# A change to a kernel

A Trainium2 kernel in raw Bass. Each change is traced through the code before it is run; then its result is given, and at the end why.

## The inputs

From the reference program:

~~~python
D_MODEL = 1024
BATCH = 1
SEQ = 512
DEPTH = 1
CHUNK = 128
N_SGU_GROUPS = 8
SGU_WIDTH = D_MODEL
SGU_GROUP_DIM = SGU_WIDTH // N_SGU_GROUPS
N_HEADS = 8
HEAD_DIM = 128
ATTN_WIDTH = N_HEADS * HEAD_DIM
Q_BLOCK = 128
D_FF = -(-8 * D_MODEL // (3 * 256)) * 256
EPS = 1e-6
_IN_SIZES = (SGU_WIDTH, SGU_WIDTH, ATTN_WIDTH, ATTN_WIDTH, ATTN_WIDTH, D_MODEL, D_MODEL, N_HEADS)
IN_WIDTH = sum(_IN_SIZES)
IN_SPLITS = tuple(int(s) for s in np.cumsum(_IN_SIZES)[:-1])
SC_WIDTH = D_MODEL // 4
SC_GROUPS = 4
SC_KERNEL = 3
SB_HEAD_DIM = 64
SB_HEADS = (D_MODEL // 4) // SB_HEAD_DIM
SB_WIDTH = SB_HEADS * SB_HEAD_DIM
SB_BLOCK = 128
SSM_INNER = D_MODEL // 2
SSM_HEAD_DIM = 64
SSM_HEADS = SSM_INNER // SSM_HEAD_DIM
SSM_GROUPS = 2
SSM_STATE = 64
SSM_CONV = 4
SSM_CHUNK = 256
SSM_CONV_DIM = SSM_INNER + 2 * SSM_GROUPS * SSM_STATE
N_BRANCH = 3
FFN_HIDDEN = -(-8 * D_MODEL // (3 * 256)) * 256
NORM_EPS = 1e-6
N_MOD = 6
IN_PROJ = sum(PROJ_SIZES)
def setup_inputs(seed=0):
    out = dict(first_inputs(seed))
    for name, value in second_inputs(seed + 1).items():
        if name != "x":
            out[name + "_2"] = value
    return out
def setup_inputs(seed=0):
    import zlib
    import numpy as np
    out = dict(_drawn_inputs(seed))
    spreads = {}
    factors = {'g_post_mix_2': 3.342,
     'g_pre_ffn_2': 2.841,
     'g_post_ffn_2': 3.59,
     'ssm_conv_b_2': 8.0,
     'ssm_a_log_2': 4.113,
     'ssm_d_2': 7.059,
     'ssm_norm_w_2': 8.0}
    for name, (base, spread) in spreads.items():
        noise = np.random.default_rng([zlib.crc32(name.encode()), seed]).standard_normal(out[name].shape)
        drawn = base * np.exp(spread * noise) if base else spread * noise
        out[name] = __import__('jax').numpy.asarray(drawn.astype(out[name].dtype))
    for name, factor in factors.items():
        out[name] = (out[name] * factor).astype(out[name].dtype)
    return out
~~~

## The kernel

This version passes the check below. Parts that the changes do not touch are left out, as marked.

~~~python
from contextlib import ExitStack
import numpy as np
import concourse.bass as bass
from concourse import mybir
F32 = mybir.dt.float32
F32R = mybir.dt.float32r
ALU = mybir.AluOpType
ACT = mybir.ActivationFunctionType
AX_X = mybir.AxisListType.X
P = 128
TOK = 512
NT = TOK // P
D = 1024
KD = D // P
# ... lines 15 to 17 left out
EPS = 1e-6
# ... lines 19 to 73 left out
def build(nc, a, out):
    with ExitStack() as ctx:
# ... lines 76 to 155 left out
        m2_lo = at("m2_lo", A + 56, [P, KD, TOK], F32R)
        sig = at("sig", A + 72, [P, 6, TOK])
        m2_tmp = at("m2_tmp", A + 84, [P, 2, TOK])
        M = 184
        ident_r = at("ident", M, [P, P], F32R)
        ident = ident_r[:].bitcast(F32)
        ones = at("ones", M + 0.5, [P, P])
        mask_qk = at("mask_qk", M + 1, [P, P], F32R)
        mask_st = at("mask_st", M + 1.5, [P, P], F32R)
        mask_strict = at("mask_strict", M + 2, [P, P], F32R)
        one_st = at("one_st", M + 2.5, [P, P])
        ones_r = at("ones_r", M + 3, [P, P], F32R)
        neg_suffix = at("neg_suffix", M + 3.5, [P, P], F32R)
        neg_ones = at("neg_ones", M + 4, [P, P], F32R)
        gain_row = at("gain_row", M + 4.5, [P, D])
        mod_acc = at("mod_acc", M + 8.5, [P, 2, 512])
        mod_raw = at("mod_raw", M + 12.5, [P, 2, 512])
        mod_hi = at("mod_hi", M + 12.5, [P, 2, 512], F32R)
        mod_lo = at("mod_lo", M + 8.5, [P, 2, 512], F32R)
        c_masked = at("c_masked", M + 12.5, [P, 2, TOK])
        xw_hi = at("xw_hi", M + 8.5, [P, NT - 1, TOK], F32R)
        bt_hi = at("bt_hi", M + 14.5, [P, NT - 1, 2, P], F32R)
        bt_lo = at("bt_lo", M + 17.5, [P, NT - 1, 2, P], F32R)
        to_end = at("to_end", M + 12.5, [HEADS, TOK - P])
        from_start = at("from_start", M + 14.5, [HEADS, TOK - P])
        states_hi = [state_hi_1] + [at(f"state_hi_{c}", M + 8.5 + 2 * (c - 2), [P, 256], F32R) for c in (2, 3)]
        states_lo = [state_lo_1] + [at(f"state_lo_{c}", M + 9.5 + 2 * (c - 2), [P, 256], F32R) for c in (2, 3)]
        states = [None] + [at(f"state_{c}", M + 9.5 + 2 * (c - 2), [P, 256]) for c in (2, 3)]
        v_hi = at("v_hi", M + 16.5, [P, 2, NT, P], F32R)
        row_a = at("row_a", M + 16.5, [HEADS, TOK])
        row_b = at("row_b", M + 18.5, [HEADS, TOK])
        silu_t = at("silu_t", M + 16.5, [P, 2, TOK])
        S0 = M + 20.5
        places = [S0]
        def small(name, n, dt=F32, parts=P):
            t = at(name, places[0], [parts, n], dt)
            places[0] += (n * 4 + 31) // 32 * 32 / KB
            return t
        wf = small("wf", 64)
        wf_both = small("wf_both", 40 * KD, F32R)
        wf2 = small("wf2", 64)
        gain_1 = small("gain_1", KD)
        gain_2 = small("gain_2", KD)
        gain_3 = small("gain_3", KD)
        gain_4 = small("gain_4", KD)
        sgu_g = small("sgu_g", KD)
        bias_f = small("bias_f", 1)
        bias_dt = small("bias_dt", 1)
        a_log = small("a_log", 1)
        a_neg = small("a_neg", 1)
        c_col = small("c_col", KD)
        c_silu = small("c_silu", KD)
        mod_sum = small("mod_sum", KD)
        shift_col = [small(f"shift{n}", KD) for n in (1, 2)]
        conv_w = small("conv_w", 6 * CONV_K)
        conv_b = small("conv_b", 6)
        short_w = small("short_w", 2 * SHORT_K)
        d_col = small("d_col", 4)
        norm_w = small("norm_w", 4)
        head_sel = small("head_sel", HEADS, F32R)
        start_sel = small("start_sel", HEADS, F32R)
        group_sel = small("group_sel", 2)
        quad_sel = small("quad_sel", 4)
        power = small("power", 1)
        w_col, whole_col, whole = (at(name, places[0] + kb, [P, n]) for name, kb, n in (
            ("w_col", 0, (NT - 1) * HEADS), ("whole_col", 3 / 32, 8), ("whole", 4 / 32, 8)))
        bn6 = small("bn6", NT * 2 * 6)
        mean_var = small("mean_var", NT * 2)
# ... lines 224 to 229 stand in the diff
        ms_ssm = small("ms_ssm", 2 * NT)
        rr_ssm = small("rr_ssm", 2 * NT)
        dt_col = small("dt_col", NT * HEADS)
        nacs_col = small("nacs_col", NT * HEADS)
        assert base + places[0] * KB <= 229344, places
        bank = ctx.enter_context(nc.psum_tensor("bank", [P, 8, 512], F32))
        def sems(*names):
            return [sem(n) for n in names]
        raw_in = sems("raw_in0", "raw_in1")
        raw_first, hi_first, lo_first = sems("raw_first", "hi_first", "lo_first")
        hi_done, lo_done = sems("hi_done", "lo_done")
        acc_full, mid_used = sems("acc_full", "mid_used")
        emptied = sems(*(f"emptied{b}" for b in range(4)))
        dve_chain, act_chain, pool_chain = sems("dve_chain", "act_chain", "pool_chain")
        consts, small_in, small_2_in, gain_1_in = sems("consts", "small_in", "small_2_in", "gain_1_in")
        x_again, wf_split = sems("x_again", "wf_split")
        x_loaded = sems(*(f"x_loaded{t}" for t in range(NT + 2)))
# ... lines 247 to 253 stand in the diff
        masked_ready = sem("masked_ready")
        mod_hi_done, mod_lo_done = sems("mod_hi_done", "mod_lo_done")
        z2_read = sem("z2_read")
        row_mm, row_lin, row_ln, row_ready, rows_turned, cols_ready = sems(
            "row_mm", "row_lin", "row_ln", "row_ready", "rows_turned", "cols_ready")
        rows_split = sem("rows_split")
        score_ready, score_added, max_ready, prob_ready, prob_scaled = sems(
            "score_ready", "score_added", "max_ready", "prob_ready", "prob_scaled")
        c_spread, c_kept = sems("c_spread", "c_kept")
        pt_ready, pt_hi_done, pt_lo_done, pv_done, head_out, gated_b = sems(
            "pt_ready", "pt_hi_done", "pt_lo_done", "pv_done", "head_out", "gated_b")
        v_hi_done, v_lo_done, b_sp_in = sems("v_hi_done", "v_lo_done", "b_sp_in")
        wsp_tr, wsp_done, v_normed, sgu_ready = sems("wsp_tr", "wsp_done", "v_normed", "sgu_ready")
        merged, merged_hi, merged_lo = sems("merged", "merged_hi", "merged_lo")
        act_hi_done, act_lo_done = sems("act_hi_done", "act_lo_done")
        pads_zero, conv_even, conv_odd, silu_x, z_silu = sems("pads_zero", "conv_even", "conv_odd", "silu_x", "z_silu")
        qk_hi_done = sem("qk_hi_done")
        z2_ready, ln_done, sp_ready, e_ready, att_ready, att_lo_done, v2_hi_done, av_done = sems(
            "z2_ready", "ln_done", "sp_ready", "e_ready", "att_ready", "att_lo_done", "v2_hi_done", "av_done")
        sp_full, sp_hi_done = sems("sp_full", "sp_hi_done")
        sb_summed, sb_hi_done, sb_lo_done = sems("sb_summed", "sb_hi_done", "sb_lo_done")
        short_done, sc_hi_done, sc_lo_done = sems("short_done", "sc_hi_done", "sc_lo_done")
        xs_turned, xs_done, xs_hi_done, xs_lo_done, cb_ready, cb_done = sems(
            "xs_turned", "xs_done", "xs_hi_done", "xs_lo_done", "cb_ready", "cb_done")
        xw_done, xw_hi_done, xw_lo_done, b_zero, b_turned, b_hi_done, b_lo_done = sems(
            "xw_done", "xw_hi_done", "xw_lo_done", "b_zero", "b_turned", "b_hi_done", "b_lo_done")
        c_sel_done = sem("c_sel_done")
        row_apart, row_exp, row_w_ready, c_row_ready, c_ready2, c_hi_done, c_lo_done = sems(
            "row_apart", "row_exp", "row_w_ready", "c_row_ready", "c_ready2", "c_hi_done", "c_lo_done")
        states_in, state_ready, state_hi_done, state_lo_done = sems("states_in", "state_ready", "state_hi_done", "state_lo_done")
        dec_ready, dec_done, g_ready, g_hi_done, g_lo_done, ys_done, y_head = sems(
            "dec_ready", "dec_done", "g_ready", "g_hi_done", "g_lo_done", "ys_done", "y_head")
        y_gated, sq_done, ss_ready, ms2_ready, rr_ready = sems("y_gated", "sq_done", "ss_ready", "ms2_ready", "rr_ready")
        rr_diags, rr_spread = sems("rr_diags", "rr_spread")
        y_normed, ssm_hi_done, ssm_lo_done = sems("y_normed", "ssm_hi_done", "ssm_lo_done")
        m2_ready, m2_hi_done, m2_lo_done = sems("m2_ready", "m2_hi_done", "m2_lo_done")
        def wait(eng, s, value):
            if not isinstance(value, int) or value > 0:
                eng.wait_ge(s, value)
        def wait_used(eng, n, pace=STILL):
            if n < 0:
                assert pace is STILL
                return
            kind, value = UNITS[n]["used"]
            if kind == "full":
                wait(eng, acc_full, value + pace.by(4 * pace.rounds))
            else:
                wait(eng, mid_used, value + pace.by(pace.mids))
        def wait_full(eng, n, b, pace=STILL):
            wait(eng, acc_full, UNITS[n]["full"] + b + 1 + pace.by(4 * pace.rounds))
        def wait_emptied(eng, n, b, pace=STILL):
            u = UNITS[n]
            wait(eng, emptied[2 * u["half"] + b], u["round"] + 1 + pace.by(pace.rounds))
        def ktiles(t, k, width):
            return t[:, :].rearrange("p (k c) -> p k c", c=width)[:, 0:k, :]
        class Chain:
            def __init__(self, eng, s):
                self.eng, self.sem, self.count, self.turn, self.each = eng, s, 0, None, 0
            def then(self, ins):
                self.count += 1
                ins.then_inc(self.sem, 1)
                self.wait()
            def wait(self):
                v = self.count if self.turn is None else self.count + self.turn * self.each
                self.eng.wait_ge(self.sem, v)
            def enter(self, turn, each):
                self.turn, self.each, self.first = turn, each, self.count
            def leave(self, turns):
                assert self.count - self.first == self.each
                self.count, self.turn = self.first + turns * self.each, None
        n_q, n_k, n_va, n_g, n_vs, n_u = (FIRST[s] for s in ("q", "k", "va", "gates", "vs", "u"))
        n_out, n_up, n_dn = FIRST["out"], FIRST["up"], FIRST["down"]
        n_qk2, n_v2, n_x, n_z, n_sc = (FIRST[s] for s in ("sbqk", "sbv", "xbc", "z", "sc"))
        n_mg, n_out2, n_up2, n_dn2 = FIRST["merge"], FIRST["out2"], FIRST["up2"], FIRST["down2"]
        WIDTH = [TOK - P * j for j in range(NT)]
        START = [sum(WIDTH[:j]) for j in range(NT)]
        ATT_TASKS = [(h, i) for h in range(HEADS) for i in range(NT)]
        SB_TASKS = [(h, j) for h in range(SB_HEADS) for j in reversed(range(NT))]
        SSD_HEADS = [0, 4, 1, 5, 2, 6, 3, 7]
        SSD_PAIRS = [0, 2, 1, 3]
        PAIR_DONE = [3, 4, 7, 8]
        CHUNKS = [slice(P * j, P * j + P) for j in range(NT)]
        SB_SUMS = (9, 13, 15)
        SB_QUARTERS = [range(5 * s // 4, 5 * (s + 1) // 4) for s in range(len(SB_TASKS))]
        MOD_PAIRS = [(0, 1), (2, 3), (6, 7), (8, 9), (4, 5), (10, 11)]
        DVE_STEPS = "m0 m1 x0 x1 n0 n1 a0 a1 h0 h1 h2 m2 h3 h4 h5 m3 h6 h7 x2 b0 x3 n2 n3 b1 g0 g1 g2 g3 g4 g5 g6 g7"
        ACT_STEPS = "q0 q1 s0 s1 n0 a0 n1 a1 h0 h1 h2 q2 h3 h4 h5 q3 h6 h7 b0 b1 s2 s3 n2 n3 g0 g1 g2 g3 g4 g5 g6 g7"
        POOL_STEPS = "p0 p1 r0 r1 p2 p3 r2 r3"
# ... lines 342 to 349 stand in the diff
        def strips(ap):
            return ap.rearrange("p (s n) -> p s n", n=256)
        def x_part(t, half):
            k = 4 * (t % 2) + 2 * half
            return x_res[:, k:k + 2, 256 * (t // 2):256 * (t // 2) + 256]
        def y_part(k, t, half):
            if k == 1:
                return y_strips[:, 2 * t:2 * t + 2, 256:512] if half == 0 else strips(y_second[:, t, :])
            return strips((y_down if k == 3 else y_out)[:, t, HALVES[half]])
        def token_half(g):
            return slice(256 * g, 256 * g + 256)
        def turned_b(cols):
            return bank[:, 4, 0:TOK - P].rearrange("p (c n) -> p c n", n=P)[:, :, cols]
        def c_bank(q):
            return 4 + (3 * q) % 2
        def dec_bank(i):
            return 4 + (3 * (i // 2) + i % 2 + 1) % 2
        def score_parts(tasks):
            return 2 * tasks - (tasks + NT - 1) // NT if tasks > 0 else tasks
        def c_row(h):
            return gates[:, KD + h, :]
        def att_cols(task):
            o = 384 * (task % 2)
            return slice(o, o + WIDTH[SB_TASKS[task][1]])
        def pt_blocks(t, i):
            return t[:, P * i:P * i + PT_STEP * (i + 1)].rearrange("p (j n) -> p j n", n=PT_STEP)[:, :, 0:P]
        def pt_row(t, j):
            return t[:, PT_STEP * j + P * j:PT_STEP * j + TOK]
        UPPER, LOWER = slice(0, SSM_HD), slice(SSM_HD, P)
        def sb_rows(h):
            return slice(SSM_HD * (h % 2), SSM_HD * (h % 2) + SSM_HD)
        def turned(k, g):
            return bank[:, 4 + k % 4, 256 * (k // 4):256 * (k // 4) + 256]
        WARM = 32
        POST_UNIT = [n_out + 3, n_dn + 11, n_out2 + 3, n_dn2 + 11]
        SMALL, SMALL_2 = 9, 14
        wf_hi, wf_lo = ktiles(wf_both, KD, 40)[:, :, 0:8], ktiles(wf_both, KD, 40)[:, :, 32:40]
        wf_raw, wf2_raw = ktiles(wf, KD, 8), ktiles(wf2, KD, 8)
        block = ctx.enter_context(nc.Block())
        @block.sync
        def _(sp):
            def kview(name):
                return a[name][0].rearrange("(k p) n -> p k n", p=P)
            w_in, w_in2 = kview("w_in"), kview("w_in_2")
            def free(n, pace=STILL):
                wait(sp, lo_done, n - 1 + pace.by(pace.units))
            def load(n, dst, src):
                sp.dma_start(dst, src).then_inc(raw_in[UNITS[n]["slot"]], 16)
            def load_f(n, w, col, pace=STILL):
                free(n, pace)
                r = ktiles(raw[UNITS[n]["slot"]], 8, 256)
                for k in (0, 4):
                    load(n, r[:, k:k + 4, :], w[:, k:k + 4, bass.ds(col, 256)])
            def load_t(n, w, k0, col, pace):
                free(n, pace)
                kt = UNITS[n]["kt"]
                r = ktiles(raw[UNITS[n]["slot"]], kt, 512)
                for k in (0, kt // 2):
                    load(n, r[:, k:k + kt // 2, :], w[:, k0 + k:k0 + k + kt // 2, bass.ds(col, 512)])
            def stream_f(n0, w, col0, turns):
                with sp.Fori(0, turns) as i:
                    for j in range(2):
                        load_f(n0 + j, w, 512 * i + (col0 + 256 * j), pair_pace(i))
            def stream_t(n0, w, col0):
                with sp.Fori(0, 2) as c:
                    for j in range(2):
                        load_t(n0 + j, w, 4 * j, 512 * c + col0, chunk_pace(c))
            def stream_up(n0, wg, wu, up_col):
# ... lines 418 to 461 left out
            def next_gain(name, k):
                wait_emptied(sp, POST_UNIT[k - 1], 3)
                sp.dma_start(gain_row[:], a[name][0].partition_broadcast(P)).then_inc(gain_in, 16)
# ... lines 465 to 519 left out
            for t in range(NT):
                for half, cols in enumerate(HALVES):
                    sp.wait_ge(x_added, 8 * 3 + 2 * t + half + 1)
                    sp.dma_start(strips(out_v[t][:, cols]), x_part(t, half)).then_inc(stored, 16)
            sp.wait_ge(stored, 32 * NT)
        @block.gpsimd
        def _(gp):
            chain = Chain(gp, pool_chain)
            then = chain.then
            def triangle(t, keep, fill, step, mult, op):
                then(gp.memset(mod_acc[:, 0, 0:P], keep))
                return gp.affine_select(out=t[:], in_=mod_acc[:, 0, 0:P], compare_op=op, fill=fill, base=0,
                                        pattern=[[step, P]], channel_multiplier=mult)
            def root(sq, t, ready):
                total = sq[:, t:t + 1]
                then(gp.tensor_scalar(total, total, sq[:, NT + t:NT + t + 1], EPS, ALU.add, ALU.add))
                gp.tensor_tensor(inv_rms[:, t:t + 1], total, power[:], ALU.pow).then_inc(ready, 1)
# ... lines 537 to 542 left out
            for t, keep, fill, step, mult, op in (
# ... lines 544 to 548 left out
                then(triangle(t, keep, fill, step, mult, op))
# ... lines 550 to 561 left out
            def post_norm(k):
                for what, t in steps(POOL_LAST if k == 3 else POOL_STEPS):
                    if what == "p":
                        gp.wait_ge(y_squared, 8 * k + NT + t + 1)
                        root(sq_y, t, y_root)
# ... lines 567 to 570 left out
            def mod_pair(pair):
                for which, chunk in enumerate(MOD_PAIRS[pair]):
# ... lines 573 to 578 left out
                    for k in range(KD):
                        s, step = k % 2, KD * m + k
                        for ahead in ([0, 1] if k == 0 else [k + 1] if k + 1 < KD else []):
                            gp.dma_start(mod_raw[:, ahead % 2, :], mod_w[ahead, :, col:col + 512]).then_inc(mod_w_in[ahead % 2], 16)
                        gp.wait_ge(mod_w_in[s], 16 * (step // 2 + 1))
# ... lines 584 to 605 left out
            for t in range(NT):
                gp.wait_ge(var_ready, t + 1)
                var = mean_var[:, 2 * t + 1:2 * t + 2]
                then(gp.tensor_scalar(var, var, EPS, None, ALU.add))
                gp.tensor_tensor(inv_rms[:, t:t + 1], var, power[:], ALU.pow).then_inc(ln_root, 1)
# ... lines 611 to 629 left out
                        ins.then_inc(conv_odd, 1)
                        gp.wait_ge(conv_odd, c // 2 + 1)
            gp.wait_ge(rows_turned, 1)
            gp.wait_ge(rows_split, 3)
            for t in (bt_hi, bt_lo):
                ins = gp.memset(t[:].bitcast(F32), 0.0)
            ins.then_inc(b_zero, 1)
            for n, c in enumerate(SSD_PAIRS):
                gp.wait_ge(y_gated, n + 1)
                sq = z_t[:, c, :]
                ins = gp.tensor_tensor(sq, y_ssm[:, c, :], y_ssm[:, c, :], ALU.mult)
                if n > 1:
                    then(ins)
                    gp.tensor_tensor(z_t[:, c - 1, :], z_t[:, c - 1, :], sq, ALU.add).then_inc(sq_done, 1)
            gp.wait_ge(ms2_ready, 1)
            gp.tensor_tensor(rr_ssm[:], ms_ssm[:], power[:, 0:1].to_broadcast([P, 2 * NT]), ALU.pow).then_inc(rr_ready, 1)
            def mod_lo_part(pair):
                gp.wait_ge(mod_hi_done, pair - 3)
                gp.tensor_tensor(mod_lo[:], mod_acc[:], mod_hi[:].bitcast(F32), ALU.subtract).then_inc(mod_lo_done, 1)
            mod_pair(4)
            mod_lo_part(4)
            post_norm(2)
            mod_pair(5)
            mod_lo_part(5)
            post_norm(3)
        @block.scalar
        def _(act):
            then = Chain(act, act_chain).then
            def split(n, pace=STILL, part=None):
                if n >= len(UNITS):
                    return
                u = UNITS[n]
                s, size = u["slot"], 512 * u["kt"]
                wait(act, raw_in[s], u["raw"] + pace.by(pace.raw[s]))
                wait_used(act, n - 2, pace)
                cols = slice(0, size) if part is None else slice(size // 2 * part, size // 2 * (part + 1))
                ins = act.copy(w_hi[s][:, cols], raw[s][:, cols])
                if part != 0:
                    ins.then_inc(hi_done, 1)
            def square(dst, src, where):
                return act.activation(dst, src, ACT.Square, scale=float(D) ** -0.5, accum_out=where)
            def first_half(n, c, j):
                wait(act, raw_in[UNITS[n]["slot"]], UNITS[n]["raw"])
                wait_used(act, n - 2)
                s = UNITS[n]["slot"]
                act.copy(w_hi[s][:, 0:1024], raw[s][:, 0:1024]).then_inc(hi_first, 1)
            def hi_part(c, gain, shift, k, g):
                act.wait_ge(tr_ready, 2 * KD * c + KD * g + 2 * (k % 4) + 2)
                if k > 3:
                    act.wait_ge(h_lo_done, 2 * KD * c + KD * g + k - 3)
                scale, src, dst = gain[:, k:k + 1], turned(k, g), h_hi[:, k, token_half(g)]
                if shift is None:
                    ins = act.activation(dst, src, ACT.Copy, scale=scale)
                elif k % 2 == 0:
                    ins = act.activation(dst, src, ACT.Identity, bias=shift[:, k:k + 1], scale=scale)
                else:
                    tmp = h_tmps[c][:, 1, 256 * (k // 2 % 2):256 * (k // 2 % 2) + 256]
                    then(act.activation(tmp, src, ACT.Identity, bias=shift[:, k:k + 1], scale=scale))
                    ins = act.copy(dst, tmp)
                ins.then_inc(h_hi_done, 1)
            def mod_hi_part(pair):
                act.wait_ge(mod_summed, 2 * pair + 2)
                act.copy(mod_hi[:], mod_acc[:]).then_inc(mod_hi_done, 1)
            def post_norm(k, n0, units, xn, gain, shift):
                def square_bank(c, t):
                    wait_full(act, n0 + units * c + units - 1, t)
                    square(y_part(k, t, c), strips(bank[:, t, :]), sq_y[:, NT * c + t:NT * c + t + 1]).then_inc(y_squared, 1)
                nxt = n0 + 2 * units
                for j in range(units):
# ... lines 699 to 704 stand in the diff
                    split(n0 + units + j + 1)
# ... lines 706 to 711 stand in the diff
                            square(y_part(k, t, half), x_part(t, half),
                                   sq_x[:, NT * half + t:NT * half + t + 1]).then_inc(x_squared, 1)
                    elif what == "n":
                        if k == 1 and t == 0:
                            wait_used(act, n0 + units + 3)
                        act.wait_ge(x_root, NT * (k + 1) + t + 1)
                        act.activation(strips(xn[:, t, 0:512]), x_part(t, 0), ACT.Copy,
                                       scale=inv_rms[:, t:t + 1]).then_inc(xn_a_ready, 1)
                    elif what in "ab":
                        n = nxt + (what == "b")
                        if t == 0:
                            first_half(n, k + 1, n - nxt)
                        else:
                            split(n, part=1)
                    else:
                        if shift is not None and what == "h" and t == 0:
                            act.wait_ge(mod_out, 2 * k)
                        hi_part(k + 1, gain, shift, t, "hg".index(what))
            def take(n, b, dst, pace=STILL, func=ACT.Copy, scale=1.0):
                wait_full(act, n, b, pace)
                act.activation(dst, bank[:, 2 * UNITS[n]["half"] + b, :], func, scale=scale).then_inc(
                    emptied[2 * UNITS[n]["half"] + b], 1)
            def chunks(n0, y, func=ACT.Copy):
                with act.Fori(0, 2) as c:
                    pace = chunk_pace(c)
                    for j in range(2):
                        split(n0 + j + 1, pace)
                    for t in range(NT):
                        take(n0 + 1, t, y[:, t, bass.ds(512 * c, 512)], pace, func)
            def hidden(n0, which):
                def tile(n, m, j, pace):
                    take(n, 0, silu_t[:, j, :], pace, ACT.Silu)
                    wait_emptied(act, n, 1, pace)
                    act.copy(m, bank[:, 4 + j, :]).then_inc(act_hi_done, 1)
                act.preload_act_table(ACT.Silu)
                tile(n0, act_hi[:, 0, :], 0, STILL)
                split(n0 + 2)
                tile(n0 + 1, act_hi[:, 1, :], 1, STILL)
                with act.Fori(0, KF // 2 - 1) as i:
                    pace = pair_pace(i)
                    for j in range(2):
                        split(n0 + 2 + j + 1, pace)
                        tile(n0 + 2 + j, act_hi[:, bass.ds(2 * i + (j + 2), 1), :].rearrange("p a n -> p (a n)"), j, pace)
            def softplus_tail():
                rb = row_b[0:HEADS, :]
                then(act.activation(rb, row_a[0:HEADS, :], ACT.Abs))
                then(act.activation(rb, rb, ACT.Exp, scale=-1.0))
                act.activation(rb, rb, ACT.Ln, bias=1.0).then_inc(row_ln, 1)
            for what, t in steps(ACT_HEAD):
                if what == "s":
                    for half, cols in enumerate(HALVES):
                        if half == 0 or t < 2:
                            act.wait_ge(x_loaded[NT * half + t], 16)
                        square(xn_1[:, t, cols], x_in[:, t, cols], sq_x[:, NT * half + t:NT * half + t + 1]).then_inc(x_squared, 1)
                elif what == "a" and t == 0:
                    act.wait_ge(raw_first, 16)
                    act.copy(w_hi[0][:, 0:1024], raw[0][:, 0:1024]).then_inc(hi_first, 1)
                elif what == "b" and t == 0:
                    first_half(n_q + 1, 0, 1)
                elif what in "ab":
                    split(n_q + (what == "b"), part=1)
                else:
                    if what == "h" and t == 0:
                        act.wait_ge(gain_1_in, 16)
                    hi_part(0, gain_1, None, t, "hg".index(what))
            for j in range(4):
                if j > 0:
                    split(n_q + j + 1)
                take(n_q + j, 0, q_t[:, 2 * j, :], STILL, ACT.Copy, float(P) ** -0.5)
# ... lines 781 to 815 left out
            for s, (h, i) in enumerate(ATT_TASKS):
                n, w = n_g + h, P * (i + 1)
                act.wait_ge(max_ready, s + 1)
                act.activation(prob[:, s % 2, 0:w], prob[:, s % 2, 0:w], ACT.Exp, bias=neg_max[:, s % 2:s % 2 + 1],
# ... lines 820 to 833 left out
            act.preload_act_table(ACT.Gelu_apprx_tanh)
# ... lines 835 to 870 left out
            for s in range(len(SB_TASKS) + 1):
                last_quarters = SB_QUARTERS[s - 1] if s > 0 else []
                if s < len(SB_TASKS):
# ... lines 874 to 879 left out
                    act.activation(t[:, 0:w], t[:, 0:w], ACT.Ln, bias=1.0).then_inc(ln_done, 1)
# ... lines 881 to 913 left out
            act.preload_act_table(ACT.Silu)
# ... lines 915 to 921 left out
            act.preload_act_table(ACT.Exp)
            def decays(i):
                act.wait_ge(dec_ready, i + 1)
                wait(act, ys_done, i - 2)
                for j, cols in enumerate(CHUNKS):
                    o = HEADS * j + SSD_HEADS[i]
                    ins = act.activation(decay[i % 3][:, cols], bank[:, dec_bank(i), cols], ACT.Exp, bias=nacs_col[:, o:o + 1])
# ... lines 929 to 970 left out
                    split(n_mg, part=i - 3)
            take(n_sc + 2, 0, sc_raw[:, 4, PAD:PAD + TOK])
            act.preload_act_table(ACT.Sigmoid)
            def gate_pair(n, g, pace):
                for f in range(2):
                    take(n, f, sig[:, 2 * g + f, :], pace, ACT.Sigmoid)
            def merged_hi_parts(pair, p, pace):
                for f in range(2):
                    act.wait_ge(m2_ready, 2 * pair + f + 1 + pace.by(2))
                    act.copy(m2_hi[:, bass.ds(2 * p + (2 * pair + f), 1), :].rearrange("p a n -> p (a n)"),
                             m2_tmp[:, f, :]).then_inc(m2_hi_done, 1)
            split(n_mg + 1)
            gate_pair(n_mg, 0, STILL)
            for c in range(2):
                act.wait_ge(short_done, c + 1)
                act.copy(sc_hi[:, c, :], sc_raw[:, 4 + c, PAD:PAD + TOK]).then_inc(sc_hi_done, 1)
            split(n_mg + 2)
            gate_pair(n_mg + 1, 1, STILL)
            split(n_mg + 3)
            for c in range(4):
                act.wait_ge(y_normed, c + 1)
                act.copy(ssm_hi[:, c, :], y_ssm[:, c, :]).then_inc(ssm_hi_done, 1)
            gate_pair(n_mg + 2, 2, STILL)
            split(n_mg + 4)
            merged_hi_parts(0, 0, STILL)
            with act.Fori(0, 3) as p:
                pace = merge_pace(p)
                for g in range(3):
                    split(n_mg + 4 + g + 1, pace)
                    gate_pair(n_mg + 4 + g, g, pace)
                split(n_mg + 8, pace)
                merged_hi_parts(1, p, pace)
            mod_hi_part(4)
            post_norm(2, n_out2, 2, xn_2, gain_4, shift_col[1])
            hidden(n_up2, 1)
            post_norm(3, n_dn2, 6, None, None, None)
        @block.vector
        def _(dve):
            chain = Chain(dve, dve_chain)
            then = chain.then
            def split(n, pace=STILL, part=None):
                if n >= len(UNITS):
                    return
                u = UNITS[n]
                s, size = u["slot"], 512 * u["kt"]
                wait(dve, hi_done, n + 1 + pace.by(pace.units))
                cols = slice(0, size) if part is None else slice(size // 2 * part, size // 2 * (part + 1))
                ins = dve.tensor_tensor(w_lo[s][:, cols], raw[s][:, cols], w_hi[s][:, cols].bitcast(F32), ALU.subtract)
                if part != 0:
                    ins.then_inc(lo_done, 1)
            def take(n, b, dst, pace=STILL):
                wait_full(dve, n, b, pace)
                dve.tensor_copy(dst, bank[:, 2 * UNITS[n]["half"] + b, :]).then_inc(emptied[2 * UNITS[n]["half"] + b], 1)
            def first_half(n, c, j):
                dve.wait_ge(hi_first, 2 * c + j + 1)
                s = UNITS[n]["slot"]
                dve.tensor_tensor(w_lo[s][:, 0:1024], raw[s][:, 0:1024], w_hi[s][:, 0:1024].bitcast(F32),
                                  ALU.subtract).then_inc(lo_first, 1)
            def lo_part(c, gain, shift, k, g):
                src, hi, lo = turned(k, g), h_hi[:, k, token_half(g)].bitcast(F32), h_lo[:, k, token_half(g)]
                if shift is None:
                    dve.wait_ge(h_hi_done, 2 * KD * c + KD * g + k + 1)
                    ins = dve.scalar_tensor_tensor(lo, src, gain[:, k:k + 1], hi, ALU.mult, ALU.subtract)
                else:
                    tmp = h_tmps[c][:, k % 2, 256 * (k // 2 % 2):256 * (k // 2 % 2) + 256]
                    dve.wait_ge(h_hi_done, 2 * KD * c + KD * g + k + 1)
                    if k % 2 == 0:
                        if k > 3 or g > 0:
                            dve.wait_ge(h_lo_done, 2 * KD * c + KD * g + k - 3)
# ... lines 1040 to 1045 stand in the diff
                    dve.tensor_tensor(y_part(k, t, c), strips(bank[:, t, :]), strips(gain_row[:, HALVES[c]]),
                                      ALU.mult).then_inc(emptied[t], 1)
                nxt = n0 + 2 * units
                wait(dve, gain_in, 16 * k)
                for j in range(units):
                    split(n0 + j + 1)
                    if k >= 2 and j == (0 if k == 2 else 4):
                        mod_gate(k + 2, k, 4 if k == 2 else 6)
# ... lines 1054 to 1059 stand in the diff
                        mod_columns(3, gain_4, True)
                for what, t in steps(DVE_LAST if k == 3 else DVE_STEPS):
                    if what == "m":
                        gain_bank(1, t)
                    elif what == "x":
                        if k == 0 and t == 0:
                            dve.wait_ge(x_again, 16)
                            wait_full(dve, POST_UNIT[0], 1)
                        if k == 0 and t == 2:
# ... lines 1069 to 1074 stand in the diff
                                                     ALU.mult, ALU.add).then_inc(x_added, 1)
                    elif what == "n":
                        if k == 1 and t == 0:
                            wait_used(dve, n0 + units + 3)
                        dve.wait_ge(x_root, NT * (k + 1) + t + 1)
                        dve.tensor_scalar(strips(xn[:, t, 512:]), x_part(t, 1), inv_rms[:, t:t + 1], None,
                                          ALU.mult).then_inc(xn_b_ready, 1)
                    elif what in "ab":
                        n = nxt + (what == "b")
                        if t == 0:
                            first_half(n, k + 1, n - nxt)
                        else:
                            split(n, part=1)
                    else:
                        if shift is not None and what == "h" and t == 0:
                            dve.wait_ge(mod_out, 2 * k)
                        lo_part(k + 1, gain, shift, t, "hg".index(what))
            def value_stats(c):
                for t in range(NT):
                    wait_emptied(dve, n_vs + 1, t, chunk_pace(c))
                    ins = dve.bn_stats(bn6[:, 6 * c + 12 * t:6 * c + 12 * t + 6], v_sgu[:, t, HALVES[c]])
                ins.then_inc(stats_done, 1)
            def mod_columns(pair, dst, scale):
                dve.wait_ge(mod_read, pair + 1)
                for w in range(2):
                    ins = dve.tensor_reduce((mod_sum if scale else dst)[:, 4 * w:4 * w + 4],
                                            bank[:, 6 + w, :].rearrange("p (q t) -> p q t", t=P), AX_X, ALU.add)
                if scale:
                    then(ins)
                    ins = dve.scalar_tensor_tensor(dst[:], mod_sum[:], 1.0, dst[:], ALU.add, ALU.mult)
                ins.then_inc(mod_out, 1)
            def hidden(n0, which):
                def tile(n, m_hi, m_lo, j, pace):
                    wait_emptied(dve, n, 0, pace)
                    wait_full(dve, n, 1, pace)
                    wait(dve, lo_done, n + 2 + pace.by(pace.units))
                    up = 2 * UNITS[n]["half"] + 1
                    dve.tensor_tensor(bank[:, 4 + j, :], bank[:, up, :], silu_t[:, j, :], ALU.mult).then_inc(emptied[up], 1)
                    dve.wait_ge(act_hi_done, KF * which + (n - n0) + 1 + pace.by(2))
                    dve.tensor_tensor(m_lo, bank[:, 4 + j, :], m_hi.bitcast(F32), ALU.subtract).then_inc(act_lo_done, 1)
                tile(n0, act_hi[:, 0, :], act_lo[:, 0, :], 0, STILL)
                split(n0 + 2)
                tile(n0 + 1, act_hi[:, 1, :], act_lo[:, 1, :], 1, STILL)
                for first, turns in ((2, 5), (12, KF // 2 - 6)) if which == 0 else ((2, KF // 2 - 1),):
                    with dve.Fori(0, turns) as i:
                        pace = pair_pace(i)
                        for j in range(2):
                            n, m = n0 + first + j, bass.ds(2 * i + (j + first), 1)
                            split(n + 1, pace)
                            tile(n, act_hi[:, m, :].rearrange("p a n -> p (a n)"), act_lo[:, m, :].rearrange("p a n -> p (a n)"), j, pace)
                    if which == 0 and first == 2:
                        dve.wait_ge(small_2_in, 16 * SMALL_2)
                        mod_columns(1, gain_3, True)
            def mod_gate(pair, k, b):
                dve.wait_ge(gain_in, 16 * k)
                dve.wait_ge(mod_read, pair + 1)
                dve.tensor_tensor(gain_row[:, 0:512], gain_row[:, 0:512], bank[:, b, :], ALU.mult)
                dve.tensor_tensor(gain_row[:, 512:1024], gain_row[:, 512:1024], bank[:, b + 1, :], ALU.mult).then_inc(mod_out, 1)
            def split_rows(src, dst):
                then(dve.tensor_scalar(dst[:], h_hi[:, 0, :].bitcast(F32), 0.0, None, ALU.mult))
                then(dve.tensor_copy(dst[0:HEADS, :], src))
                dve.tensor_tensor(dst[32:32 + HEADS, :], src, dst[0:HEADS, :].bitcast(F32), ALU.subtract).then_inc(rows_split, 1)
            for what, t in steps(DVE_HEAD):
                if what == "n":
                    dve.wait_ge(x_root, t + 1)
                    for cols, ready in zip(HALVES, (xn_a_ready, xn_b_ready)):
                        dve.tensor_scalar(xn_1[:, t, cols], x_in[:, t, cols], inv_rms[:, t:t + 1], None, ALU.mult).then_inc(ready, 1)
                elif what in "ab" and t == 0:
                    first_half(n_q + (what == "b"), 0, int(what == "b"))
                elif what in "ab":
                    split(n_q + (what == "b"), part=1)
                else:
                    if what == "h" and t == 0:
                        dve.wait_ge(gain_1_in, 16)
                    lo_part(0, gain_1, None, t, "hg".index(what))
# ... lines 1150 to 1178 left out
            for s in range(len(ATT_TASKS) + 3):
# ... lines 1180 to 1182 left out
                if s < len(ATT_TASKS):
# ... lines 1184 to 1197 left out
                    then(dve.reciprocal(row_inv[:, b:b + 1], row_sum[:, b:b + 1]))
# ... lines 1199 to 1225 left out
            for t in range(NT):
                dve.wait_ge(ln_root, t + 1)
                dve.tensor_scalar(v_sgu[:, t, :], v_sgu[:, t, :], mean_var[:, 2 * t:2 * t + 1], inv_rms[:, t:t + 1],
# ... lines 1229 to 1273 left out
            def convolve(c, k):
# ... lines 1275 to 1279 left out
                elif k > 0:
# ... lines 1281 to 1283 left out
            def sum_head(h):
                o, total = bank[:, 6 + h % 2, :], sb_sum[sb_rows(h), :]
                dve.wait_ge(av_done, NT * (h + 1))
                wait(dve, sb_lo_done, h - 1)
                then(dve.tensor_copy(total, o[SSM_HD:P, :]))
                dve.tensor_tensor(total, total, o[0:SSM_HD, :], ALU.add).then_inc(sb_summed, 1)
# ... lines 1290 to 1477 left out
            dve.tensor_scalar(ms_ssm[:], bank[:, 4, 0:2 * NT], 1.0 / 256, EPS, ALU.mult, ALU.add).then_inc(ms2_ready, 1)
# ... lines 1479 to 1985 left out
~~~

## The check

Each version is built for the chip and then run in the instruction-level simulator with its race detector on. The run must end, and the outputs must be finite and agree with the reference within bounds. A version can fail by a data race, a semaphore race, a deadlock, NaN or inf, wrong values, a read of memory that it has not written, or a refusal by the build. The simulator fills memory that was never written with NaN and refuses most reads of bytes that still belong to an earlier tile.

## Change 1, to the kernel above

~~~diff
--- before.py
+++ after.py
@@ -224,6 +224,8 @@
         sq_y = small("sq_y", 2 * NT)
         sq_x = small("sq_x", 2 * NT)
         inv_rms = small("inv_rms", NT)
+        rms_y = small("rms_y", NT)
+        root_tmp = small("root_tmp", 2)
         neg_max = small("neg_max", 2)
         row_sum = small("row_sum", 2)
         row_inv = small("row_inv", 2)
@@ -247,7 +249,7 @@
         y_squared, x_squared, y_root, x_root, ln_root = sems("y_squared", "x_squared", "y_root", "x_root", "ln_root")
         xn_a_ready, xn_b_ready, tr_ready = sems("xn_a_ready", "xn_b_ready", "tr_ready")
         h_hi_done, h_lo_done, stats_done, var_ready = sems("h_hi_done", "h_lo_done", "stats_done", "var_ready")
-        gain_in, x_added, stored = sems("gain_in", "x_added", "stored")
+        gain_in, x_added, stored, sq_shifted = sems("gain_in", "x_added", "stored", "sq_shifted")
         c_ready, mod_zero, mod_b_in, mod_summed = sems("c_ready", "mod_zero", "mod_b_in", "mod_summed")
         mod_w_in = sems("mod_w_in0", "mod_w_in1")
         mod_read, mod_out = sems("mod_read", "mod_out")
@@ -342,8 +344,8 @@
         DVE_HEAD = "n0 n1 a0 h0 h1 h2 h3 a1 h4 h5 h6 h7 b0 n2 n3 b1 g0 g1 g2 g3 g4 g5 g6 g7"
         ACT_HEAD = "s0 s1 a0 h0 h1 h2 h3 a1 h4 h5 h6 h7 b0 s2 s3 b1 g0 g1 g2 g3 g4 g5 g6 g7"
         DVE_LAST = "m0 x0 m1 x1 m2 x2 m3 x3"
-        ACT_LAST = "q0 q1 q2 q3"
-        POOL_LAST = "p0 p1 p2 p3"
+        ACT_LAST = "q0 q1 q2 e2 q3 e3"
+        POOL_LAST = "p0 p1"
         def steps(order):
             return [(step[0], int(step[1])) for step in order.split()]
         HALVES = [slice(0, 512), slice(512, 1024)]
@@ -699,6 +701,8 @@
                     split(n0 + j + 1)
                     if k == 3 and j == 1:
                         mod_hi_part(5)
+                if k == 3:
+                    act.preload_act_table(ACT.Sqrt)
                 for t in range(NT):
                     square_bank(0, t)
                 for j in range(units - 1):
@@ -706,6 +710,11 @@
                 for what, t in steps(ACT_LAST if k == 3 else ACT_STEPS):
                     if what == "q":
                         square_bank(1, t)
+                    elif what == "e":
+                        act.wait_ge(y_squared, 8 * k + NT + t + 1)
+                        act.wait_ge(sq_shifted, 1)
+                        act.activation(rms_y[:, t:t + 1], sq_y[:, NT + t:NT + t + 1], ACT.Sqrt,
+                                       bias=sq_y[:, t:t + 1]).then_inc(y_root, 1)
                     elif what == "s":
                         for half in range(2):
                             act.wait_ge(x_added, 8 * k + 2 * t + half + 1)
@@ -1040,6 +1049,14 @@
                         then(dve.tensor_scalar(tmp, src, gain[:, k:k + 1], shift[:, k:k + 1], ALU.mult, ALU.add))
                     ins = dve.tensor_tensor(lo, tmp, hi, ALU.subtract)
                 ins.then_inc(h_lo_done, 1)
+            def refine_root(t):
+                total, step, inv = root_tmp[:, 0:1], root_tmp[:, 1:2], inv_rms[:, t:t + 1]
+                dve.wait_ge(sq_shifted, 1)
+                then(dve.tensor_tensor(total, sq_y[:, t:t + 1], sq_y[:, NT + t:NT + t + 1], ALU.add))
+                then(dve.reciprocal(inv, rms_y[:, t:t + 1]))
+                then(dve.scalar_tensor_tensor(step, inv, inv, total, ALU.mult, ALU.mult))
+                then(dve.tensor_scalar(step, step, -0.5, 1.5, ALU.mult, ALU.add))
+                then(dve.tensor_tensor(inv, inv, step, ALU.mult))
             def post_norm(k, n0, units, old, xn, gain, shift):
                 def gain_bank(c, t):
                     dve.wait_ge(y_squared, 8 * k + NT * c + t + 1)
@@ -1054,6 +1071,8 @@
                         dve.wait_ge(mod_out, 3 + k)
                 for t in range(NT):
                     gain_bank(0, t)
+                if k == 3:
+                    dve.tensor_scalar(sq_y[:, 2:NT], sq_y[:, 2:NT], EPS, None, ALU.add).then_inc(sq_shifted, 1)
                 for j in range(units - 1):
                     split(n0 + units + j + 1)
                     if k == 1 and j == 2:
@@ -1069,6 +1088,8 @@
                             wait_full(dve, POST_UNIT[0], 3)
                         wait_emptied(dve, POST_UNIT[k], t)
                         dve.wait_ge(y_root, NT * k + t + 1)
+                        if k == 3 and t > 1:
+                            refine_root(t)
                         for half in range(2):
                             was = strips(old[:, t, HALVES[half]]) if k == 0 else x_part(t, half)
                             dve.scalar_tensor_tensor(x_part(t, half), y_part(k, t, half), inv_rms[:, t:t + 1], was,
~~~

### Trace

1. Hunks in order.
 - 224: new columns `rms_y` [P,4] and `root_tmp` [P,2].
 - 247: new semaphore `sq_shifted`.
 - 342: `ACT_LAST` gains `e2` and `e3`; `POOL_LAST` shrinks to `p0 p1`.
 - 699: a Sqrt table preload on ScalarE for k == 3.
 - 706: step "e" computes a Sqrt of `sq_y[:, NT+t]` with bias `sq_y[:, t]` into `rms_y`, incrementing `y_root`.
 - 1040: `refine_root` on VectorE writes `root_tmp` and `inv_rms[:, t]`.
 - 1054: VectorE adds EPS to `sq_y[:, 2:4]` and increments `sq_shifted`.
 - 1069: `refine_root(t)` is called for k == 3, t > 1.

2. Space. Does the small area still fit? It starts at M + 20.5 = 204.5 KiB = 209408 bytes. The `small` calls, each rounded up to 32 bytes, give: wf 256, wf_both 1280, wf2 256, four gains 128, sgu_g 32, four one-column items 128, c_col/c_silu/mod_sum 96, shifts 64, conv_w 96, conv_b 32, short_w 32, d_col and norm_w 64, head_sel to power 160, bn6 192, mean_var 32, sq_y/sq_x/inv_rms 96, neg_max/row_sum/row_inv 96, ms/rr 64, dt_col and nacs_col 256. That is 3360. The new items add 32 + 32, giving 3424, so 212832 plus `base`. The value of `base` is in a left-out line. If it is the 16 KiB descriptor carveout, the total is 229216 against 229344, leaving 128 bytes. The assert would hold; the hidden `base` leaves this conditional. The overlays `w_col` (96 bytes), `whole_col` and `whole` end 160 bytes after the start of `bn6`, inside its 192, so they do not reach the new names.

3. Who writes the operands of `e2`? `sq_y[:, 6]` comes from `square_bank(1, 2)`, the y_squared increment numbered 24 + 4 + 2 + 1 = 31, and the step waits for 31 before reading. `sq_y[:, 2]` comes from `square_bank(0, 2)`, then from VectorE's EPS addition. VectorE issues that after `gain_bank(0, 3)`, which waited for 24 + 3 + 1 = 28, so all four first-half sums have landed. ScalarE then holds on `act.wait_ge(sq_shifted, 1)`. For t = 3 the corresponding wait is 32. These reads are ordered and of written bytes.

4. Is there a cycle between ScalarE and VectorE? VectorE reaches the shift after `gain_bank(0, 0..3)`, before the next group of `split` calls, needing y_squared 28. ScalarE produces 25 to 28 before its own next group of splits and before any "e". The shift therefore never needs anything behind `e2`. No cycle arises here.

5. Pool overlap. `root(sq_y, t, y_root)` runs now only for t = 0 and 1, touching columns 0, 1, 4 and 5 and writing `inv_rms[:, 0:2]`. The shift touches columns 2 and 3. The byte ranges are disjoint. EPS is added once on each path.

6. Arithmetic. With S = sum + EPS, `rms_y` is about sqrt(S); `inv` is 1/rms_y; `step` is inv²·S; then 1.5 − 0.5·step; then inv·step. That is one Newton step for S^-0.5. In `refine_root`, column t already carries EPS, so `total` is S. Each of the five instructions goes through `then`, which waits on its completion, so the same-engine read hazard named in the Trainium skill (VectorE: the DRAIN does not make a read-after-write safe) is covered. The last one is also waited for before `scalar_tensor_tensor` takes `inv_rms[:, t:t+1]`. All operands are fp32 SBUF columns starting at partition 0, which VectorE may take.

7. The Sqrt preload sits before the final squares. Those use Square, and the splits use Copy. The ScalarE page counts cheap functions as filler in every set and says that a load is placed before activations that need one. A wrong table is not indicated.

8. The shared counter. Before the change `y_root` was raised only by Pool, in order t = 0, 1, 2, 3: values 13, 14, 15, 16 for k = 3. Now it has two producers: Pool for p0 and p1 through `.then_inc(ready, 1)`, ScalarE for e2 and e3 through `.then_inc(y_root, 1)`. VectorE waits `dve.wait_ge(y_root, NT * k + t + 1)`: 13 before x0, 14 before x1, 15 before x2, 16 before x3. Is p0 ordered before e2?
 - Pool p0: waits y_squared 29, runs a `tensor_scalar` with its chain wait, then the pow that raises `y_root`. p1 waits 30 and does the same.
 - ScalarE: q0, q1 and q2 give 29, 30 and 31, then e2 waits y_squared 31 and sq_shifted 1.
 Both waits of e2 are met by ScalarE's own squares and VectorE's shift. Neither involves Pool. `square_bank(1, 2)` itself waits only `acc_full`.

9. Could an indirect path through VectorE supply the order? For it, q2 or e2 would have to depend on x0. `sq_shifted` is raised before m0 and x0. The last unit's `acc_full` counts are printed only as waits; its banks 0 to 3 were released by `gain_bank(0, t)`, also before x0. The TensorE lines are left out, but no printed release for that unit follows x0. So nothing printed orders e2 after Pool's p0 or p1.

10. Bad interleaving by hand. `y_root` stands at 12. ScalarE finishes q0, q1, q2 and e2 while Pool is still in p0: `y_root` becomes 13. VectorE's x0 passes and reads `inv_rms[:, 0:1]`, which Pool has not yet written for this round. Likewise 14 can be p0 + e2, or e2 + e3, while `inv_rms[:, 1:2]` is pending. For x2, value 15 needs three of four increments, and ScalarE's pair is in order, so e2 is always included; `rms_y[:, 2]` is safe. At 16 everything is in. The faulty waits are thus 13 and 14. On likely timing Pool's tiny ops may beat the 512-column square q2, but that is a duration, not an order.

11. Write-after-read on `inv_rms[:, 2:4]`: earlier ScalarE reads for round 2 precede its squares in round 3, and VectorE has waited for those squares. This closes through y_squared.

12. Weighing. Reads, arithmetic and progress are sound; the space total depends on an unseen `base` but appears to fit. The remaining fault is that `y_root` 13 and 14 can be met by either Pool's or ScalarE's increments with no edge between them. The detector is expected to report that as a semaphore race. The unordered read of `inv_rms[:, 0:1]` against Pool's write is its consequence, so a data race report is the second possibility. The forecast is a semaphore race on `y_root` in the last norm.

Verdict before the run: it fails with a semaphore race (chance of passing: 5 in 100).

### Result

The version failed with a semaphore race.

~~~text
SemaphoreRace: Activation (I-3528) increments semaphore 130:y_root from 14 to 15 and is not ordered after DVE (I-5450)'s wait for it >= 13, which can be met by Pool (I-1808) (incremented it to 13) and also by this update: on hardware the wait may pass after either.
~~~

## Trying a fix

Step 10 found it: I-3528 is `e2`, raising `y_root` from 14 to 15 here; DVE's wait for 13 is `x0`, met by Pool's `p0`. Waiting for `NT * k + 2`, 14, orders both `e` steps after Pool's two roots and needs no second counter.

~~~diff
--- before.py
+++ after.py
@@ -714,4 +714,5 @@
                         act.wait_ge(y_squared, 8 * k + NT + t + 1)
                         act.wait_ge(sq_shifted, 1)
+                        act.wait_ge(y_root, NT * k + 2)
                         act.activation(rms_y[:, t:t + 1], sq_y[:, NT + t:NT + t + 1], ACT.Sqrt,
                                        bias=sq_y[:, t:t + 1]).then_inc(y_root, 1)
~~~

Before `e2`, only Pool can bring `y_root` to 14, so 13 and 14 mean `p0` and `p1`, and ScalarE's increments follow them. The new wait closes no cycle: Pool's roots need y_squared 29 and 30, which `q0` and `q1` supply before `e2`. No space or semaphore is added. What remains is a fault hidden behind the first, in the table load or the refinement; both read as sound. Chance of passing: 90 in 100.

The patched version passed the check.

The run confirms that `act.wait_ge(y_root, NT * k + 2)` closes the race and builds; the patched version was not run on a chip. The patch cures the fault: ScalarE's two increments now follow both of Pool's. It gives up the overlap of `e2`, `q3` and `e3` with Pool's `p0` and `p1`. That I-3528 is `e2` is inferred; the message names no step.

## Why change 1 failed

The message reports a case of this rule: a wait for a count is unsafe when it can also be met by an increment that it did not count and that is ordered after neither the wait nor the counted increments. Before the change Pool alone raised `y_root`, in order. A chip could be harmed too: the Trainium skill's overview says engines run in parallel and synchronise only through semaphores. No version was run on a chip, so wrong output there was not observed.

The trace in hindsight. The forecast was right. Steps 8 to 10 decided it: two producers on `y_root`, and `e2`'s waits met without Pool.

One count in step 10 is false: "The faulty waits are thus 13 and 14". The wait for 15 can also be met by different increments: p0 + p1 + e2, or p0 + e2 + e3 with p1 pending. Its count is therefore ambiguous too, though the `rms_y[:, 2]` that `x2` reads is ready in both cases.

Step 2's `base` of 16 KiB was a guess; that the patched version built shows that the space fits. Step 9 rested partly on left-out TensorE lines, and the message confirms the missing order. The Newton arithmetic of step 6 and the `inv_rms` reuse of step 11 are settled for the simulator by the patched version, which keeps both and passed.

To carry over. When part of a loop's work moves to another engine but keeps raising the old counting semaphore, list every producer of that semaphore and, for each wait, look for an edge that orders every increment it does not count after the wait or after the increments it counts. Without one, a count such as 13 does not say whose result is ready.
